# A change to a kernel

A Trainium2 kernel in Tile for eight cores. Each change is traced through the code before it is run; then its result is given, and at the end why.

## The inputs

From the reference program:

~~~python
D_MODEL = 1024
BATCH = 1
SEQ = 512
DEPTH = 2
GRID_W = 64
CTX_LEN = 256
N_MIXERS = 2
HGRN_HEAD_DIM = 128
HGRN_HEADS = D_MODEL // HGRN_HEAD_DIM
CHUNK = 64
CONV_WIDTH = 3
D_FF = 4 * D_MODEL
N_REC_LAYERS = (DEPTH + N_MIXERS - 1) // N_MIXERS
N_CONV_LAYERS = DEPTH // N_MIXERS
EPS = 1e-6
kernel_name = 'hybrid_hgrn2_shortconv_dit'
_first_inputs = setup_float32
_narrow_inputs = setup_float32
_drawn_inputs = setup_float32
def setup_float32(seed: int = 0) -> dict:
    key = jax.random.key(0)
    ks = jax.random.split(key, 19)
    nrm = jax.random.normal
    f32 = jnp.float32
    d = D_MODEL
    return {
        'x': nrm(ks[0], (BATCH, SEQ, d), f32),
        'c': nrm(ks[1], (BATCH, d), f32),
        'ctx': nrm(ks[2], (BATCH, CTX_LEN, d), f32),
        'c_ctx': nrm(ks[3], (d,), f32),
        'ada_w': nrm(ks[4], (DEPTH, d, 6 * d), f32) * (0.5 * d ** -0.5),
        'ada_b': 0.02 * nrm(ks[5], (DEPTH, 6 * d), f32),
        'norm1': 1.0 + 0.02 * nrm(ks[6], (DEPTH, d), f32),
        'norm2': 1.0 + 0.02 * nrm(ks[7], (DEPTH, d), f32),
        'norm_f': 1.0 + 0.02 * nrm(ks[8], (d,), f32),
        'mlp_w1': nrm(ks[9], (DEPTH, d, D_FF), f32) * d ** -0.5,
        'mlp_w2': nrm(ks[10], (DEPTH, D_FF, d), f32) * D_FF ** -0.5,
        'hgrn_w_in': nrm(ks[11], (N_REC_LAYERS, d, 5 * d), f32) * d ** -0.5,
        'hgrn_lb': nrm(ks[12], (2, N_REC_LAYERS, d), f32),
        'hgrn_gnorm': 1.0 + 0.02 * nrm(ks[13], (N_REC_LAYERS, d), f32),
        'hgrn_w_out': nrm(ks[14], (N_REC_LAYERS, d, d), f32) * d ** -0.5,
        'conv_w_in': nrm(ks[15], (N_CONV_LAYERS, d, 3 * d), f32) * d ** -0.5,
        'conv_w': nrm(ks[16], (N_CONV_LAYERS, CONV_WIDTH, d), f32) * CONV_WIDTH ** -0.5,
        'conv_b': 0.02 * nrm(ks[17], (N_CONV_LAYERS, d), f32),
        'conv_w_out': nrm(ks[18], (N_CONV_LAYERS, d, d), f32) * d ** -0.5,
    }
def setup_float32(seed=0):
    import zlib
    import numpy as np
    out = dict(_first_inputs(seed))
    spreads = {}
    factors = {}
    for name, (base, spread) in spreads.items():
        noise = np.random.default_rng([zlib.crc32(name.encode()), seed]).standard_normal(out[name].shape)
        drawn = base * np.exp(spread * noise) if base else spread * noise
        out[name] = __import__('jax').numpy.asarray(drawn.astype(out[name].dtype))
    for name, factor in factors.items():
        out[name] = (out[name] * factor).astype(out[name].dtype)
    return out
def setup_float32(seed=0):
    out = dict(_narrow_inputs(seed))
    wider = {'ctx': 12.0,
     'c_ctx': 12.0,
     'norm1': 5.23,
     'norm2': 4.9,
     'norm_f': 3.4,
     'hgrn_gnorm': 12.0,
     'conv_b': 11.34}
    for name, times in wider.items():
        mean = out[name].mean()
        out[name] = (mean + times * (out[name] - mean)).astype(out[name].dtype)
    return out
def setup_float32(seed=0):
    import zlib
    import numpy as np
    out = dict(_drawn_inputs(seed))
    spreads = {}
    factors = {}
    for name, (base, spread) in spreads.items():
        noise = np.random.default_rng([zlib.crc32(name.encode()), seed]).standard_normal(out[name].shape)
        drawn = base * np.exp(spread * noise) if base else spread * noise
        out[name] = __import__('jax').numpy.asarray(drawn.astype(out[name].dtype))
    for name, factor in factors.items():
        out[name] = (out[name] * factor).astype(out[name].dtype)
    return out
def setup_inputs():
    return {k: jnp.asarray(v).astype(jnp.bfloat16) for k, v in setup_float32(0).items()}
~~~

## The kernel

This version passes the check below. Parts that the changes do not touch are left out, as marked.

~~~python
import ml_dtypes
import numpy as np
from concourse import bass, mybir
ALL = ("core_a", "core_b", "hbm")
AF = mybir.ActivationFunctionType
ALU = mybir.AluOpType
BF = mybir.dt.bfloat16
F32 = mybir.dt.float32
I32 = mybir.dt.int32
GROUPS = [list(range(8))]
EPS = 1e-6
NS = 2
T = 512 // NS
def constants():
    t, u = np.arange(128)[:, None], np.arange(128)[None, :]
    h = 64 * (u // 64)
    mats = [
# ... lines 18 to 21 left out
        np.ones((128, 128)),
    ]
    return np.concatenate([np.asarray(m, np.float32) for m in mats], axis=1).astype(ml_dtypes.bfloat16)
def input_shard_spec():
    return {}
def kernel(tc, ins, outs):
# ... lines 28 to 37 left out
    with tc.sbuf_pool(name="w", bufs=1) as wp, \
            tc.psum_pool(name="ps", bufs=8) as pp:
        def psum(name, dt=F32, shape=(128, 512)):
            return pp.tile(list(shape), dt, name=name, tag="ps")
        ga_cm = tc.sbuf_pool(name="gla", bufs=1)
        ap = ga_cm.__enter__()
        cc = wp.tile([128, 2, 8], BF, name="cc")
        nc.sync.dma_start(out=cc[:, 0, :], in_=ins["c"][0].rearrange("(p k) -> p k", k=8))
        nc.sync.dma_start(out=cc[:, 1, :], in_=ins["c_ctx"].rearrange("(p k) -> p k", k=8))
        ada0 = wp.tile([128, 8, 256], BF, name="ada0")
        nc.sync.dma_start(out=ada0[:], in_=ins["ada_w"][0].rearrange("(p k) n -> p k n", k=8)[:, :, bass.ds(pid * 256, 256)])
        cst = wp.tile([128, 8, 128], BF, name="cst")
        nc.sync.dma_start(out=cst[:].rearrange("p a b -> p (a b)"), in_=nc.inline_tensor(constants(), name="consts")[:, :])
        ident, ones = cst[:, 0, :], cst[:, 7, :]
# ... lines 52 to 58 left out
        vec = wp.tile([128, 40], BF, name="vec")
        vf = wp.tile([128, 40], F32, name="vf")
        with nc.allow_non_contiguous_dma("per-partition parameters"):
            nc.scalar.dma_start(out=vec[:, 0:2], in_=ins["ada_b"][0][bass.ds(pid * 256, 256)].rearrange("(j p) -> p j", p=128))
            nc.scalar.dma_start(out=vec[:, 32:40], in_=ins["norm1"][0].rearrange("(k p) -> p k", p=128))
        nc.scalar.preload_act_table_set("natural_log_exp_and_others")
        epst = wp.tile([128, 1], F32, name="epst")
        nc.vector.memset(epst[:], EPS)
        zer = wp.tile([128, 64], BF, name="zer")
        nc.vector.memset(zer[:], 0.0)
        scs, q1z = [], []
        for d in range(2):
            sc = wp.tile([128, 4, 128], BF, name=f"scs{d}")
            nc.gpsimd.memset(sc[:], 0.0)
            scs.append(sc)
            qz = wp.tile([128, 8, 64], BF, name=f"q1z{d}")
            nc.gpsimd.memset(qz[:], 0.0)
            q1z.append(qz)
        sil_e = wp.tile([128, 16], F32, name="sil_e")
        sil_l = wp.tile([128, 16], F32, name="sil_l")
        nc.scalar.activation(sil_e[:], cc[:].rearrange("p w k -> p (w k)"), AF.Exp, scale=-1.0)
        nc.scalar.activation(sil_l[:], sil_e[:], AF.Ln, bias=1.0)
        nc.scalar.activation(sil_e[:], sil_l[:], AF.Exp, scale=-1.0)
        sil = wp.tile([128, 8, 2], BF, name="sil")
        nc.vector.tensor_tensor(out=sil[:].rearrange("p k w -> p w k"), in0=cc[:],
                                in1=sil_e[:].rearrange("p (w k) -> p w k", w=2), op=ALU.mult)
        nc.vector.tensor_copy(vf[:, 0:2], vec[:, 0:2])
        psa = psum("psa", shape=(128, 2, 2))
# ... lines 87 to 89 left out
        own1 = wp.tile([128, 2, 2], F32, name="own1")
        own1_i = nc.vector.tensor_tensor(out=own1[:], in0=psa[:], in1=vf[:, 0:2].unsqueeze(2).broadcast_to([128, 2, 2]), op=ALU.add)
        all1 = wp.tile([128, 8, 4], F32, name="all1")
        with tc.collective(replica_groups=GROUPS, shared_outs=[all1[:]], sems=1) as col:
            inc = col.remote_dma_broadcast_einops(all1[:], own1[:].rearrange("p a b -> p (a b)"), remote_sem=col.sems[0], repeat="R p f -> S p R f")
            col.wait_inc(col.sems[0], inc, acquire=[all1[:]])
        all1t = all1[:].rearrange("p r (j w) -> p (r j) w", w=2)
        am = wp.tile([128, 8, 2], F32, name="am")
        nc.vector.scalar_tensor_tensor(out=am[:], in0=all1t[:, 8:16, :], scalar=1.0,
                                       in1=vec[:, 32:40].unsqueeze(2).broadcast_to([128, 8, 2]), op0=ALU.add, op1=ALU.mult)
        win = wp.tile([128, 8, 5, 128], BF, name="win")
# ... lines 101 to 103 left out
        adaR = [wp.tile([128, 8, 512], BF, name="adaR0"), wp.tile([128, 8, 768], BF, name="adaR1")]
        for l in range(2):
            n = (512, 768)[l]
            src = ins["ada_w"][l].rearrange("(p k) n -> p k n", k=8)[:, :, bass.ds(pid * n + 2048 * (1 - l), n)]
            for i in range(2 + l):
                ks = slice(4 * i, 4 * i + 4) if l == 0 else slice((0, 3, 6)[i], (3, 6, 8)[i])
                nc.sync.dma_start(out=adaR[l][:, ks, :], in_=src[:, ks, :])
        with nc.allow_non_contiguous_dma("per-partition parameters"):
            for o, i in (
                (vec[:, 2:6], ins["ada_b"][0][bass.ds(pid * 512 + 2048, 512)].rearrange("(j p) -> p j", p=128)),
                (vec[:, 6:12], ins["ada_b"][1][bass.ds(pid * 768, 768)].rearrange("(j p) -> p j", p=128)),
                (vec[:, 12:14].unsqueeze(2), ins["norm1"].rearrange("l (r p) -> p l r", p=128)[:, :, bass.ds(pid, 1)]),
                (vec[:, 14:16].unsqueeze(2), ins["norm2"].rearrange("l (r p) -> p l r", p=128)[:, :, bass.ds(pid, 1)]),
                (vec[:, 16:19].unsqueeze(2), ins["conv_w"][0].rearrange("l (r p) -> p l r", p=128)[:, :, bass.ds(pid, 1)]),
                (vec[:, 19:20], ins["conv_b"][0].rearrange("(r p) -> p r", p=128)[:, bass.ds(pid, 1)]),
                (vec[:, 20:21], ins["hgrn_gnorm"][0].rearrange("(r p) -> p r", p=128)[:, bass.ds(pid, 1)]),
                (vec[:, 21:22], ins["norm_f"].rearrange("(r p) -> p r", p=128)[:, bass.ds(pid, 1)]),
            ):
                nc.sync.dma_start(out=o, in_=i)
        nc.gpsimd.tensor_copy(vf[:, 2:22], vec[:, 2:22])
        xo = wp.tile([128, 4, 128], BF, name="xo")
        nc.sync.dma_start(out=xo[:], in_=xsrc[:, :, own])
        def load(name, shape, pairs):
            tl = wp.tile(shape, BF, name=name)
            for o, i in pairs(tl):
                nc.sync.dma_start(out=o, in_=i)
            return tl
        wo = load("wo", [128, 8, 128], lambda tl: [(tl[:], ins["hgrn_w_out"][0].rearrange("(k p) n -> p k n", p=128)[:, :, own])])
        def load_mlp(l):
            w1 = load(f"w1_{l}", [128, 8, 512], lambda tl: [
                (tl[:, 4 * i:4 * i + 4, :], ins["mlp_w1"][l].rearrange("(k p) n -> p k n", p=128)[:, 4 * i:4 * i + 4, bass.ds(pid * 512, 512)])
                for i in range(2)])
            w2 = load(f"w2_{l}", [128, 4, 1024], lambda tl: [
                (tl[:, 2 * i:2 * i + 2, :], ins["mlp_w2"][l][bass.ds(pid * 512, 512), :].rearrange("(k p) n -> p k n", p=128)[:, 2 * i:2 * i + 2, :])
                for i in range(2)])
            return w1, w2
        mlp_w = [load_mlp(0)]
        cin = load("cin", [128, 8, 3, 128], lambda tl: [
            (tl[:, :, j, :], ins["conv_w_in"][0].rearrange("(k p) (j n) -> p k j n", p=128, j=3)[:, :, j, own]) for j in range(3)])
        cwo = load("cwo", [128, 8, 128], lambda tl: [(tl[:], ins["conv_w_out"][0].rearrange("(k p) n -> p k n", p=128)[:, :, own])])
        mlp_w.append(load_mlp(1))
        ss = wp.tile([128, 6], F32, name="ss")
        rst = wp.tile([128, 6], F32, name="rst")
        hT = ap.tile([128, 8, 768], BF, name="hT")
        for i in range(3):
            for t in range(2 * i, 2 * i + 2):
                junk = ap.tile([128, 1024], BF, name="junk", bufs=2)
                if t % 2 == 0:
                    nc.scalar.activation(junk[:], xt[:, t, :], AF.Square, accum_out=ss[:, t:t + 1])
                else:
                    nc.vector.scalar_tensor_tensor(out=junk[:], in0=xt[:, t, :], scalar=1.0, in1=xt[:, t, :],
                                                   op0=ALU.mult, op1=ALU.mult, accum_out=ss[:, t:t + 1])
            sl = slice(2 * i, 2 * i + 2)
            nc.scalar.activation(rst[:, sl], ss[:, sl], AF.Ln, scale=1.0 / 1024, bias=epst[:])
            nc.scalar.activation(rst[:, sl], rst[:, sl], AF.Exp, scale=-0.5)
            for t in range(2 * i, 2 * i + 2):
                nc.vector.tensor_scalar(out=xt[:, t, :], in0=xt[:, t, :], scalar1=rst[:, t:t + 1], scalar2=None, op0=ALU.mult)
            for g in range(2):
                pt = psum("pt", dt=BF, shape=(128, 4, 256))
                for dt in range(4):
                    for t in range(2):
                        nc.tensor.transpose(pt[:, dt, 128 * t:128 * t + 128], xt[:, 2 * i + t, 128 * (4 * g + dt):128 * (4 * g + dt) + 128], ident)
                o = hT[:, 4 * g:4 * g + 4, 256 * i:256 * i + 256]
                if g == 0:
                    nc.scalar.activation(o, pt[:], AF.Copy)
                else:
                    nc.vector.tensor_copy(o, pt[:])
        for lo, hi, w in ((0, 512, 0), (512, 768, 1)):
            for dt in range(8):
                nc.vector.tensor_scalar(out=hT[:, dt, lo:hi], in0=hT[:, dt, lo:hi], scalar1=am[:, dt, w:w + 1],
                                        scalar2=all1t[:, dt, w:w + 1], op0=ALU.mult, op1=ALU.add)
        gn = ap.tile([128, 6, 2, 128], BF, name="gn")
        kk = ap.tile([128, 6, 2, 128], BF, name="kk")
        for i in range(3):
            pz = psum("pz", shape=(128, 2, 256))
            for t in range(2):
                tok = slice(256 * i + 128 * t, 256 * i + 128 * t + 128)
                for k in range(8):
                    nc.tensor.matmul(pz[:, t, :], lhsT=hT[:, k, tok], rhs=win[:, k, 0:2, :].rearrange("p j n -> p (j n)"), start=k == 0, stop=k == 7)
            e = ap.tile([128, 2, 256], F32, name="ze", bufs=2)
            nc.scalar.activation(e[:], pz[:], AF.Exp, scale=-1.0)
            g = gn[:, 2 * i:2 * i + 2, :, :].rearrange("p t d n -> p t (d n)")
            nc.scalar.activation(g, e[:], AF.Ln, bias=1.0)
            nc.scalar.activation(e[:], g, AF.Exp, scale=-1.0)
            nc.vector.tensor_scalar(out=kk[:, 2 * i:2 * i + 2, :, :].rearrange("p t d n -> p t (d n)"), in0=e[:],
                                    scalar1=-1.0, scalar2=1.0, op0=ALU.mult, op1=ALU.add)
        def swish(j, name):
            px = psum(name + "x")
            for k in range(8):
                nc.tensor.matmul(px[:], lhsT=win[:, k, j, :], rhs=hT[:, k, 0:512], start=k == 0, stop=k == 7)
            e = ap.tile([128, 512], F32, name=name + "e")
            nc.scalar.activation(e[:], px[:], AF.Exp, scale=-1.0)
            nc.scalar.activation(e[:], e[:], AF.Ln, bias=1.0)
            s = ap.tile([128, 512], BF, name=name + "s")
            nc.scalar.activation(s[:], e[:], AF.Exp, scale=-1.0)
            o = ap.tile([128, 512], BF, name=name + "o")
# ... lines 200 to 205 stand in the diff
            for i, t in enumerate(tiles):
                for k in range(8):
                    nc.tensor.matmul(pv[:, i, :], lhsT=hT[:, k, 128 * t:128 * t + 128], rhs=win[:, k, 2, :], start=k == 0, stop=k == 7)
            nc.vector.tensor_copy(vT[:, tiles[0]:tiles[-1] + 1, :], pv[:])
        psr = psum("psr", shape=(128, 10))
        for j in range(10):
            w = adaR[0][:, :, 128 * j:128 * j + 128] if j < 4 else adaR[1][:, :, 128 * (j - 4):128 * (j - 4) + 128]
            for k in range(8):
                nc.tensor.matmul(psr[:, j:j + 1], lhsT=w[:, k, :], rhs=sil[:, k, 0:1], start=k == 0, stop=k == 7)
        own2 = wp.tile([128, 10], F32, name="own2")
        nc.vector.tensor_tensor(out=own2[:], in0=psr[:], in1=vf[:, 2:12], op=ALU.add)
        all2a = wp.tile([128, 8, 4], F32, name="all2a")
        all2b = wp.tile([128, 8, 6], F32, name="all2b")
        with tc.collective(replica_groups=GROUPS, shared_outs=[all2a[:], all2b[:]], sems=1) as col:
            inc = col.remote_dma_broadcast_einops(all2a[:], own2[:, 0:4], remote_sem=col.sems[0], repeat="R p f -> S p R f")
            inc += col.remote_dma_broadcast_einops(all2b[:], own2[:, 4:10], remote_sem=col.sems[0], repeat="R p f -> S p R f")
            col.wait_inc(col.sems[0], inc, acquire=[all2a[:], all2b[:]])
        fa = all2a[:].rearrange("p r j -> p (r j)")
        fb = all2b[:].rearrange("p r j -> p (r j)")
        mods = wp.tile([128, 10], F32, name="mods")
        nc.vector.tensor_copy(mods[:, 0:4].unsqueeze(2), fa.rearrange("p (j r) -> p j r", r=8)[:, :, bass.ds(pid, 1)])
        nc.vector.tensor_copy(mods[:, 4:10].unsqueeze(2), fb.rearrange("p (j r) -> p j r", r=8)[:, :, bass.ds(pid, 1)])
        scl = wp.tile([128, 3], F32, name="scl")
        for i, (j, n) in enumerate(((2, 14), (5, 13), (8, 15))):
            nc.vector.tensor_scalar(out=scl[:, i:i + 1], in0=mods[:, j:j + 1], scalar1=1.0, scalar2=vf[:, n:n + 1], op0=ALU.add, op1=ALU.mult)
        shf = wp.tile([128, 3, 8], BF, name="shf")
        for i, src in enumerate((fa[:, 8:16], fb[:, 0:8], fb[:, 24:32])):
            nc.vector.tensor_copy(shf[:, i, :], src)
        def shift_bias(i, w, n, name):
            pb = psum(name, shape=(128, n))
            for j in range(n):
                for k in range(8):
                    nc.tensor.matmul(pb[:, j:j + 1], lhsT=w(k, j), rhs=shf[:, i, k:k + 1], start=k == 0, stop=k == 7)
            b = wp.tile([128, n], F32, name=name + "b")
            nc.vector.tensor_copy(b[:], pb[:])
            return b
        po = psum("po")
        nc.vector.memset(po[:], 0.0)
        pec = psum("pec", shape=(128, 2, 2, 128))
        for d in range(2):
            first, second = (4, 5) if d == 0 else (5, 4)
            nc.tensor.matmul(pec[:, d, first - 4, :], lhsT=RM[d], rhs=gn[:, first, d, :], start=True, stop=False)
            nc.tensor.matmul(pec[:, d, first - 4, :], lhsT=ones, rhs=gn[:, second, d, :], start=False, stop=True)
            nc.tensor.matmul(pec[:, d, second - 4, :], lhsT=RM[d], rhs=gn[:, second, d, :], start=True, stop=True)
        Ec = ap.tile([128, 2, 2, 128], BF, name="Ec")
        nc.scalar.activation(Ec[:], pec[:], AF.Exp, scale=-1.0)
        k2c = ap.tile([128, 2, 2, 128], BF, name="k2c")
        nc.vector.tensor_tensor(out=k2c[:], in0=Ec[:], in1=kk[:, 4:6, :, :].rearrange("p t d n -> p d t n"), op=ALU.mult)
        for d in range(2):
            early, late = (0, 64) if d == 0 else (64, 0)
            mid, last = (31, 127) if d == 0 else (32, 0)
            order = [0, 1, 2, 3] if d == 0 else [3, 2, 1, 0]
            pd, pc, pe = psum(f"pd{d}", shape=(128, 4, 128)), psum(f"pc{d}", shape=(128, 4, 128)), psum(f"pe{d}", shape=(128, 4, 128))
            for t in range(4):
                nc.tensor.matmul(pd[:, t, :], lhsT=gn[:, t, d, :], rhs=RD[d], start=True, stop=True)
                nc.tensor.matmul(pc[:, t, :], lhsT=gn[:, t, d, :], rhs=RC[d], start=True, stop=True)
                nc.tensor.matmul(pe[:, t, :], lhsT=RM[d], rhs=gn[:, t, d, :], start=True, stop=True)
            pkt = psum(f"pkt{d}", dt=BF, shape=(128, 4, 128))
            for t in range(4):
                nc.tensor.transpose(pkt[:, t, :], kk[:, t, d, :], ident)
            A1 = ap.tile([128, 4, 128], BF, name=f"A1{d}")
            A2 = ap.tile([128, 4, 128], BF, name=f"A2{d}")
            Aq = ap.tile([128, 4, 128], BF, name=f"Aq{d}")
            Ak = ap.tile([128, 4, 128], BF, name=f"Ak{d}")
            nc.scalar.activation(A2[:], pd[:], AF.Exp)
            nc.scalar.activation(A1[:], pd[:], AF.Exp, scale=-1.0)
            nc.scalar.activation(Ak[:], pe[:], AF.Exp, scale=-1.0)
            nc.scalar.activation(Aq[:], pc[:], AF.Exp, scale=-1.0)
            dec = ap.tile([128, 2, 4], F32, name=f"dec{d}")
            nc.vector.tensor_copy(dec[:, 0, :].unsqueeze(2), pc[:, :, last:last + 1])
            nc.vector.tensor_copy(dec[:, 1, :].unsqueeze(2), pc[:, :, early + mid - 0:early + mid + 1])
            nc.vector.tensor_tensor(out=dec[:, 1, :].unsqueeze(2), in0=pc[:, :, late + mid:late + mid + 1], in1=dec[:, 1, :].unsqueeze(2), op=ALU.subtract)
            nc.scalar.activation(dec[:], dec[:], AF.Exp, scale=-1.0)
            k1 = ap.tile([128, 4, 128], BF, name=f"k1{d}")
            nc.vector.tensor_tensor(out=k1[:], in0=pkt[:], in1=A2[:], op=ALU.mult)
            q3 = qs[:].rearrange("p (t s) -> p t s", s=128)
            q1 = ap.tile([128, 4, 128], BF, name=f"q1{d}")
            nc.vector.tensor_tensor(out=q1[:], in0=q3, in1=A1[:], op=ALU.mult)
            hz = slice(32, 64) if d == 0 else slice(0, 32)
            q1v = q1[:].rearrange("p t (h s) -> p (t h) s", s=64)
            nc.vector.tensor_copy(q1z[d][:, :, hz], q1v[:, :, hz])
            ko = ap.tile([128, 4, 64], BF, name=f"ko{d}")
            nc.vector.tensor_tensor(out=ko[:], in0=k1[:, :, early:early + 64], in1=dec[:, 1, :].unsqueeze(2).broadcast_to([128, 4, 64]), op=ALU.mult)
            k2 = ap.tile([128, 4, 128], BF, name=f"k2{d}")
            nc.vector.tensor_tensor(out=k2[:], in0=kk[:, 0:4, d, :], in1=Ak[:], op=ALU.mult)
            q2 = ap.tile([128, 4, 128], BF, name=f"q2{d}")
            nc.vector.tensor_tensor(out=q2[:], in0=q3, in1=Aq[:], op=ALU.mult)
            psc = psum(f"psc{d}", shape=(128, 4, 128))
            for t in range(4):
                for half in range(2):
                    for b in range(2):
                        r = 64 * half + 32 * b
                        cs = slice(64 * half, 64 * half + 64)
                        rhs = q1[:, t, cs] if b == d else q1z[d][:, 2 * t + half, :]
                        nc.tensor.matmul(psc[r:r + 32, t, cs], lhsT=k1[:, t, r:r + 32], rhs=rhs, start=True, stop=True, tile_position=(0, r))
                es, ls = slice(early, early + 64), slice(late, late + 64)
                nc.tensor.matmul(psc[es, t, ls], lhsT=ko[:, t, :], rhs=q1[:, t, ls], start=True, stop=True, tile_position=(0, early))
                nc.tensor.matmul(psc[ls, t, es], lhsT=k1[:, t, ls], rhs=zer[:], start=True, stop=True, tile_position=(0, late))
            nc.vector.copy_predicated(out=scs[d][:], mask=RC[d].bitcast(mybir.dt.uint16).unsqueeze(1).broadcast_to([128, 4, 128]), data=psc[:])
            pu = psum(f"pu{d}", shape=(128, 4, 128))
            for i in range(2):
                nc.tensor.matmul(pu[:, 0, :], lhsT=k2c[:, d, i, :], rhs=vT[:, 4 + i, :], start=i == 0, stop=i == 1)
            for i in range(3):
                nc.tensor.matmul(pu[:, 1 + i, :], lhsT=k2[:, order[i], :], rhs=vT[:, order[i], :], start=True, stop=True)
            S = ap.tile([128, 4, 128], F32, name=f"S{d}")
            Sb = ap.tile([128, 4, 128], BF, name=f"Sb{d}")
            nc.vector.tensor_copy(S[:, 0, :], pu[:, 0, :])
            for i in range(4):
                if i < 3:
                    nc.vector.scalar_tensor_tensor(out=S[:, i + 1, :], in0=S[:, i, :], scalar=dec[:, 0, order[i]:order[i] + 1],
                                                   in1=pu[:, i + 1, :], op0=ALU.mult, op1=ALU.add)
                nc.gpsimd.tensor_copy(Sb[:, i, :], S[:, i, :])
            for t in range(4):
# ... lines 319 to 342 stand in the diff
            return full
        with tc.high_priority():
            of = [gather("of", ob[:, T * s:T * s + T], s) for s in range(NS)]
        xT = wp.tile([128, 512], F32, name="xT")
        pxo = psum("pxo", dt=BF, shape=(128, 512))
# ... lines 348 to 367 stand in the diff
                nc.tensor.matmul(pr[:], lhsT=ones[0:8, :], rhs=allp[:, i * T:i * T + T], start=i == 0, stop=i == 1)
            r = ap.tile([128, T], F32, name="rstd", bufs=3)
# ... lines 370 to 385 stand in the diff
        def residual(st, ps, g, name, s):
            n = ap.tile([128, T], F32, name=f"{name}{s}")
# ... lines 388 to 443 stand in the diff
            for j in (2, 1, 0):
                pj = psum("pj", shape=(128, T))
                linear(pj[:], lambda k: cin[:, k, j, :], [full[:, k, :] for k in range(8)])
                us[j] = ap.tile([128, T], F32, name=f"cu{j}", bufs=2)
                nc.vector.tensor_tensor(out=us[j][:], in0=pj[:], in1=r[:], op=ALU.mult)
            nc.scalar.activation(us[2][:], us[2][:], AF.Identity, bias=b[:, 2:3])
            R = T // 64
            cx = ap.tile([128, R, 66], F32, name="cx", bufs=2)
            nc.gpsimd.memset(cx[:], 0.0)
            v3 = lambda t: t[:].rearrange("p (r w) -> p r w", w=64)
            nc.vector.scalar_tensor_tensor(out=cx[:, :, 1:65], in0=v3(us[1]), scalar=b[:, 1:2], in1=v3(us[2]), op0=ALU.add, op1=ALU.mult)
            y = ap.tile([128, R, 64], F32, name="cy", bufs=2)
            nc.scalar.activation(y[:], cx[:, :, 1:65], AF.Identity, scale=vf[:, 17:18], bias=vf[:, 19:20])
            nc.vector.scalar_tensor_tensor(out=y[:], in0=cx[:, :, 0:64], scalar=vf[:, 16:17], in1=y[:], op0=ALU.mult, op1=ALU.add)
            nc.vector.scalar_tensor_tensor(out=y[:], in0=cx[:, :, 2:66], scalar=vf[:, 18:19], in1=y[:], op0=ALU.mult, op1=ALU.add)
            z = ap.tile([128, T], BF, name="cz", bufs=2)
            nc.vector.scalar_tensor_tensor(out=v3(z), in0=v3(us[0]), scalar=b[:, 0:1], in1=y[:], op0=ALU.add, op1=ALU.mult)
            st["zf"] = gather("zf", z[:], s)
        def conv_out(s, st):
# ... lines 463 to 525 stand in the diff
~~~

## The check

Each version is built for the chip and then run in the instruction-level simulator with its race detector on. The run must end, and the outputs must be finite and agree with the reference within bounds. A version can fail by a data race, a semaphore race, a deadlock, NaN or inf, wrong values, a read of memory that it has not written, or a refusal by the build. The simulator fills memory that was never written with NaN and refuses most reads of bytes that still belong to an earlier tile. Tile gives a tile its slot at its first write; tiles of one tag take their slots in the order in which the code first writes them, while other ready work may be reordered; a deadlock over slots is found when the kernel is built.

## Change 1, to the kernel above

~~~diff
--- before.py
+++ after.py
@@ -200,6 +200,9 @@
             nc.vector.tensor_tensor(out=o[:], in0=px[:], in1=s[:], op=ALU.mult)
             return o
         qs = swish(3, "q")
+        gs = swish(4, "g")
+        gsn = ap.tile([128, 512], BF, name="gsn")
+        nc.vector.tensor_scalar(out=gsn[:], in0=gs[:], scalar1=vf[:, 20:21], scalar2=None, op0=ALU.mult)
         vT = ap.tile([128, 6, 128], BF, name="vT")
         for half, tiles in enumerate(([0, 1, 2, 3], [4, 5])):
             pv = psum(f"pv{half}", shape=(128, len(tiles), 128))
@@ -319,24 +322,24 @@
                 nc.tensor.matmul(po[:, 128 * t:128 * t + 128], lhsT=vT[:, t, :], rhs=scs[d][:, t, :], start=False, stop=False, skip_group_check=True)
             for i, t in enumerate(order):
                 nc.tensor.matmul(po[:, 128 * t:128 * t + 128], lhsT=Sb[:, i, :], rhs=q2[:, t, :], start=False, stop=d == 1, skip_group_check=True)
-        gs = swish(4, "g")
-        osq = ap.tile([128, 512], BF, name="osq")
-        nc.scalar.activation(osq[:], po[:], AF.Square)
-        pm = psum("pm")
-        nc.tensor.matmul(pm[:], lhsT=ones, rhs=osq[:], start=True, stop=True)
-        ors = ap.tile([128, 512], F32, name="ors")
-        nc.scalar.activation(ors[:], pm[:], AF.Ln, scale=1.0 / 128, bias=epst[:])
-        nc.scalar.activation(ors[:], ors[:], AF.Exp, scale=-0.5)
-        nc.vector.tensor_tensor(out=ors[:], in0=po[:], in1=ors[:], op=ALU.mult)
         ob = wp.tile([128, 512], BF, name="ob")
         for s in range(NS):
             sl = slice(T * s, T * s + T)
-            nc.vector.scalar_tensor_tensor(out=ob[:, sl], in0=ors[:, sl], scalar=vf[:, 20:21], in1=gs[:, sl], op0=ALU.mult, op1=ALU.mult)
+            osq = ap.tile([128, T], BF, name="osq", bufs=2)
+            nc.scalar.activation(osq[:], po[:, sl], AF.Square)
+            pm = psum("pm", shape=(128, T))
+            nc.tensor.matmul(pm[:], lhsT=ones, rhs=osq[:], start=True, stop=True)
+            og = ap.tile([128, T], F32, name="og", bufs=2)
+            nc.vector.tensor_tensor(out=og[:], in0=po[:, sl], in1=gsn[:, sl], op=ALU.mult)
+            ors = ap.tile([128, T], F32, name="ors", bufs=2)
+            nc.scalar.activation(ors[:], pm[:], AF.Ln, scale=1.0 / 128, bias=epst[:])
+            nc.scalar.activation(ors[:], ors[:], AF.Exp, scale=-0.5)
+            nc.vector.tensor_tensor(out=ob[:, sl], in0=og[:], in1=ors[:], op=ALU.mult)
         ga_cm.__exit__(None, None, None)
         st_cm = tc.sbuf_pool(name="streams", bufs=1, reuse_waits="tile")
         ap = st_cm.__enter__()
         def gather(name, src, s):
-            full = ap.tile([128, 8, T], BF, name=f"{name}{s}")
+            full = ap.tile([128, 8, T], BF, name=f"{name}{s}", tag=f"full{1 if name == 'of' else 2}{s}")
             with tc.collective(replica_groups=GROUPS, shared_outs=[full[:]], sems=1, stream=f"s{s}") as col:
                 inc = col.remote_dma_broadcast_einops(full[:], src, remote_sem=col.sems[0], repeat="R p f -> S p R f")
                 col.wait_inc(col.sems[0], inc, acquire=[full[:]])
@@ -348,20 +351,25 @@
         for t in range(4):
             nc.tensor.transpose(pxo[:, 128 * t:128 * t + 128], xo[:, t, :], ident)
         nc.scalar.activation(xT[:], pxo[:], AF.Copy)
-        bias = [shift_bias(0, lambda k, j: mlp_w[0][0][:, k, 128 * j:128 * j + 128], 4, "bm0"), None, None]
+        bias = [shift_bias(0, lambda k, j: mlp_w[0][0][:, k, 128 * j:128 * j + 128], 4, "bm0"),
+                shift_bias(1, lambda k, j: cin[:, k, j, :], 3, "bcv"),
+                shift_bias(2, lambda k, j: mlp_w[1][0][:, k, 128 * j:128 * j + 128], 4, "bm1")]
+        def as_row(cols, name):
+            pw = psum(name + "p", shape=(128, 128))
+            for i in range(len(cols)):
+                nc.tensor.matmul(pw[:], lhsT=cols[i].broadcast_to([128, 128]), rhs=ident, start=i == 0, stop=i == len(cols) - 1)
+            row = wp.tile([128, 128], F32, name=name)
+            nc.scalar.activation(row[:], pw[:], AF.Copy)
+            return row
+        g2s = wp.tile([128, 2], BF, name="g2s")
+        nc.vector.tensor_copy(g2s[:, 0:1], mods[:, 9:10])
+        nc.vector.tensor_tensor(out=g2s[:, 1:2], in0=mods[:, 9:10], in1=g2s[:, 0:1], op=ALU.subtract)
+        g2row = as_row([g2s[:, 0:1], g2s[:, 1:2]], "g2row")
+        nfrow = as_row([vec[:, 21:22]], "nfrow")
         def linear(ps, w, src):
             n = len(src)
             for k in range(n):
                 nc.tensor.matmul(ps, lhsT=w(k), rhs=src[k], start=k == 0, stop=k == n - 1)
-        def sumsq(x, name, s):
-            sq = ap.tile([128, T], BF, name="sq", bufs=2)
-            nc.scalar.activation(sq[:], x, AF.Square)
-            pss = psum("pss", shape=(1, T))
-            nc.tensor.matmul(pss[:], lhsT=ones[:, 0:1], rhs=sq[:], start=True, stop=True)
-            part = ap.tile([1, 2, T], BF, name="sspart", bufs=2)
-            nc.scalar.activation(part[:, 0, :], pss[:], AF.Copy)
-            nc.vector.tensor_tensor(out=part[:, 1, :], in0=pss[:], in1=part[:, 0, :], op=ALU.subtract)
-            return part[:].rearrange("p a t -> p (a t)")
         def rstd_from(allp, name, s):
             pr = psum("pr", shape=(128, T))
             for i in range(2):
@@ -370,16 +378,22 @@
             nc.scalar.activation(r[:], pr[:], AF.Ln, scale=1.0 / 1024, bias=epst[:])
             nc.scalar.activation(r[:], r[:], AF.Exp, scale=-0.5)
             return r
+        def norm_scale(st, i, s):
+            hb = st["hb"] = ap.tile([128, T], BF, name=f"hb{s}", bufs=2)
+            nc.vector.tensor_scalar(out=hb[:], in0=st["x"][:], scalar1=scl[:, i:i + 1], scalar2=None, op0=ALU.mult)
+            sq = st["sq"] = ap.tile([128, T], BF, name=f"sq{s}", bufs=2)
+            nc.scalar.activation(sq[:], st["x"][:], AF.Square)
         def norm_gather(st, i, s):
-            x = st["x"]
-            hb = ap.tile([128, T], BF, name=f"hb{s}", bufs=2)
-            nc.vector.tensor_scalar(out=hb[:], in0=x[:], scalar1=scl[:, i:i + 1], scalar2=None, op0=ALU.mult)
-            part = sumsq(x[:], "n", s)
-            full = ap.tile([128, 8, T], BF, name=f"n{i}{s}")
+            pss = psum("pss", shape=(1, T))
+            nc.tensor.matmul(pss[:], lhsT=ones[:, 0:1], rhs=st["sq"][:], start=True, stop=True)
+            part = ap.tile([1, 2, T], BF, name="sspart", bufs=2)
+            nc.scalar.activation(part[:, 0, :], pss[:], AF.Copy)
+            nc.vector.tensor_tensor(out=part[:, 1, :], in0=pss[:], in1=part[:, 0, :], op=ALU.subtract)
+            full = ap.tile([128, 8, T], BF, name=f"n{i}{s}", tag=f"full{i % 2}{s}")
             allp = ap.tile([8, 2 * T], BF, name=f"n{i}p{s}")
             with tc.collective(replica_groups=GROUPS, shared_outs=[full[:], allp[:]], sems=2, stream=f"s{s}") as col:
-                inc = col.remote_dma_broadcast_einops(full[:], hb[:], remote_sem=col.sems[0], repeat="R p f -> S p R f")
-                inc2 = col.remote_dma_broadcast_einops(allp[:], part, remote_sem=col.sems[1], repeat="R p f -> S (R p) f")
+                inc = col.remote_dma_broadcast_einops(full[:], st["hb"][:], remote_sem=col.sems[0], repeat="R p f -> S p R f")
+                inc2 = col.remote_dma_broadcast_einops(allp[:], part[:].rearrange("p a t -> p (a t)"), remote_sem=col.sems[1], repeat="R p f -> S (R p) f")
                 col.wait_inc(col.sems[0], inc, acquire=[full[:]])
                 col.wait_inc(col.sems[1], inc2, acquire=[allp[:]])
             st["full"], st["allp"] = full, allp
@@ -388,56 +402,77 @@
             r = nc.vector.scalar_tensor_tensor(out=n[:], in0=ps, scalar=g, in1=st["x"][:], op0=ALU.mult, op1=ALU.add)
             st["x"] = n
             return r
-        def mlp_up(l, s, st):
-            full, r = st["full"], rstd_from(st["allp"], "n", s)
-            w1 = mlp_w[l][0]
-            if l == 1 and s == 0:
-                bias[2] = shift_bias(2, lambda k, j: mlp_w[1][0][:, k, 128 * j:128 * j + 128], 4, "bm1")
-            b = bias[0 if l == 0 else 2]
-            hid = st["hid"] = ap.tile([128, 4, T], BF, name=f"hid{s}")
-            for f in range(4):
+        def mlp_up(l, s, st, lo=0, hi=4):
+            if lo == 0:
+                st["r"] = rstd_from(st["allp"], "n", s)
+                st["hid"] = ap.tile([128, 4, T], BF, name=f"hid{s}")
+            full, r, hid, w1, b = st["full"], st["r"], st["hid"], mlp_w[l][0], bias[0 if l == 0 else 2]
+            for f in range(lo, hi):
                 ph = psum("ph", shape=(128, T))
                 linear(ph[:], lambda k: w1[:, k, 128 * f:128 * f + 128], [full[:, k, :] for k in range(8)])
                 u = ap.tile([128, T], BF, name="u", bufs=3)
                 nc.vector.tensor_tensor(out=u[:], in0=ph[:], in1=r[:], op=ALU.mult)
                 nc.scalar.activation(u[:], u[:], AF.Relu, bias=b[:, f:f + 1])
                 nc.vector.tensor_tensor(out=hid[:, f, :], in0=u[:], in1=u[:], op=ALU.mult)
-        def mlp_down(l, s, st, lo=0, hi=8):
-            w2, hid = mlp_w[l][1], st["hid"]
+        def mlp_down(s, st, lo=0, hi=8):
+            w2, hid = mlp_w[0][1], st["hid"]
             if lo == 0:
                 st["part"] = ap.tile([128, 8, T], BF, name=f"part{s}")
             part = st["part"]
-            for dt in range(lo, hi):
-                py = psum("py", shape=(128, T))
-                linear(py[:], lambda k: w2[:, k, 128 * dt:128 * dt + 128], [hid[:, k, :] for k in range(4)])
-                if dt % 2 == 0:
-                    nc.scalar.activation(part[:, dt, :], py[:], AF.Copy)
-                else:
-                    nc.vector.tensor_copy(part[:, dt, :], py[:])
-            if hi < 8:
-                return
-            recv = ap.tile([128, 8, T], BF, name=f"recv{l}{s}")
+            n = 4 if lo == 0 and hi >= 4 else 1
+            for d0 in range(lo, hi, n):
+                n = min(n, hi - d0)
+                pys = [psum("py", shape=(128, T)) for _ in range(n)]
+                for ks in ((0, 1, 2), (3,)):
+                    for i in range(n):
+                        for k in ks:
+                            dt = d0 + i
+                            nc.tensor.matmul(pys[i][:], lhsT=w2[:, k, 128 * dt:128 * dt + 128], rhs=hid[:, k, :], start=k == 0, stop=k == 3)
+                for i in range(n):
+                    if i % 2 == 0:
+                        nc.scalar.activation(part[:, d0 + i, :], pys[i][:], AF.Copy)
+                    else:
+                        nc.vector.tensor_copy(part[:, d0 + i, :], pys[i][:])
+            if hi == 8:
+                send_parts(0, s, st)
+        def send_parts(l, s, st):
+            recv = ap.tile([128, 8, T], BF, name=f"recv{l}{s}", tag=f"recv{s}")
             with tc.collective(replica_groups=GROUPS, shared_outs=[recv[:]], sems=1, stream=f"s{s}") as col:
-                inc = col.remote_dma_broadcast_einops(recv[:], part[:], remote_sem=col.sems[0], rearrange="R p S f -> S p R f")
+                inc = col.remote_dma_broadcast_einops(recv[:], st["part"][:], remote_sem=col.sems[0], rearrange="R p S f -> S p R f")
                 col.wait_inc(col.sems[0], inc, acquire=[recv[:]])
             st["recv"] = recv
-        def reduced(l, s, st):
+        TT = T // 128
+        def mlp_last(s, st, ts):
+            w2, hid = mlp_w[1][1], st["hid"]
+            if ts[0] == 0:
+                st["part"] = ap.tile([128, 8, T], BF, name=f"part{s}")
+            part = st["part"][:].rearrange("p r (t n) -> p r t n", n=128)
+            for t in ts:
+                pys = [psum("pyl", shape=(128, 4, 128)) for _ in range(2)]
+                for ks in ((0, 1, 2), (3,)):
+                    for h in range(2):
+                        for k in ks:
+                            nc.tensor.matmul(pys[h][:].rearrange("p r n -> p (r n)"), lhsT=hid[:, k, 128 * t:128 * t + 128],
+                                             rhs=w2[:, k, 512 * h:512 * h + 512], start=k == 0, stop=k == 3)
+                nc.scalar.activation(part[:, 0:4, t, :], pys[0][:], AF.Copy)
+                nc.vector.tensor_copy(part[:, 4:8, t, :], pys[1][:])
+            if ts[-1] == TT - 1:
+                send_parts(1, s, st)
+        def reduced(st, s):
             px = psum("px", shape=(128, T))
             linear(px[:], lambda k: ident, [st["recv"][:, k, :] for k in range(8)])
-            residual(st, px[:], mods[:, 3:4] if l == 0 else mods[:, 9:10], f"xm{l}", s)
+            residual(st, px[:], mods[:, 3:4], "xm", s)
         def wout(s, st):
             full = of[s]
             py = psum("pyo", shape=(128, T))
             linear(py[:], lambda k: wo[:, k, :], [full[:, k, :] for k in range(8)])
             st["x"] = xT[:, T * s:T * s + T]
             residual(st, py[:], mods[:, 0:1], "x1", s)
-            norm_gather(st, 0, s)
+            norm_scale(st, 0, s)
         def conv_in(s, st):
-            reduced(0, s, st)
-            norm_gather(st, 1, s)
+            reduced(st, s)
+            norm_scale(st, 1, s)
         def conv(s, st):
-            if s == 0:
-                bias[1] = shift_bias(1, lambda k, j: cin[:, k, j, :], 3, "bcv")
             full, r = st["full"], rstd_from(st["allp"], "n", s)
             b = bias[1]
             us = [None] * 3
@@ -463,63 +498,88 @@
             py = psum("pyo", shape=(128, T))
             linear(py[:], lambda k: cwo[:, k, :], [st["zf"][:, k, :] for k in range(8)])
             residual(st, py[:], mods[:, 6:7], "x3", s)
-            norm_gather(st, 2, s)
-        def fin_norm(s, st):
-            reduced(1, s, st)
-            part = sumsq(st["x"][:], "nf", s)
-            allp = ap.tile([8, 2 * T], BF, name=f"nfp{s}")
-            with tc.collective(replica_groups=GROUPS, shared_outs=[allp[:]], sems=1, stream=f"s{s}") as col:
-                inc2 = col.remote_dma_broadcast_einops(allp[:], part, remote_sem=col.sems[0], repeat="R p f -> S (R p) f")
-                col.wait_inc(col.sems[0], inc2, acquire=[allp[:]])
-            st["allp"] = allp
-        def fin_out(s, st):
-            r = rstd_from(st["allp"], "nf", s)
-            yb = ap.tile([128, T], BF, name="yb", bufs=2)
-            nc.vector.scalar_tensor_tensor(out=yb[:], in0=st["x"][:], scalar=vf[:, 21:22], in1=r[:], op0=ALU.mult, op1=ALU.mult)
-            n = T // 128
-            py = psum("pyt", dt=BF, shape=(128, n, 128))
-            for t in range(n):
-                nc.tensor.transpose(py[:, t, :], yb[:, 128 * t:128 * t + 128], ident)
-            yt = ap.tile([128, n, 128], BF, name="yt", bufs=2)
-            nc.vector.tensor_copy(yt[:], py[:])
-            full = ap.tile([128, n, 8, 128], BF, name=f"yfull{s}")
+            norm_scale(st, 2, s)
+            x3 = ap.tile([128, 2, T], BF, name=f"x3b{s}")
+            nc.scalar.activation(x3[:, 0, :], st["x"][:], AF.Copy)
+            nc.gpsimd.tensor_tensor(out=x3[:, 1, :], in0=st["x"][:], in1=x3[:, 0, :], op=ALU.subtract)
+            st["x3b"] = x3
+        def turn(s, st):
+            p3 = psum("p3", shape=(128, TT, 128))
+            for t in range(TT):
+                for i in range(2):
+                    nc.tensor.matmul(p3[:, t, :], lhsT=st["x3b"][:, i, 128 * t:128 * t + 128], rhs=ident, start=i == 0, stop=i == 1)
+            x3T = st["x3T"] = ap.tile([128, TT, 128], F32, name=f"x3T{s}")
+            nc.scalar.activation(x3T[:], p3[:], AF.Copy)
+        def fin(s, st):
+            px = psum("pxl", shape=(128, TT, 128))
+            linear(px[:].rearrange("p t n -> p (t n)"), lambda k: ident, [st["recv"][:, k, :] for k in range(8)])
+            x4 = ap.tile([128, TT, 128], F32, name="x4", bufs=2)
+            nc.vector.tensor_tensor(out=x4[:], in0=px[:], in1=g2row[:].unsqueeze(1).broadcast_to([128, TT, 128]), op=ALU.mult)
+            nc.vector.tensor_tensor(out=x4[:], in0=x4[:], in1=st["x3T"][:], op=ALU.add)
+            y = ap.tile([128, TT, 130], BF, name=f"y{s}")
+            for t in range(TT):
+                junk = ap.tile([128, 128], F32, name="junk4", bufs=2)
+                nc.scalar.activation(junk[:], x4[:, t, :], AF.Square, accum_out=y[:, t, 128:130].bitcast(F32))
+            nc.vector.tensor_tensor(out=y[:, :, 0:128], in0=x4[:], in1=nfrow[:].unsqueeze(1).broadcast_to([128, TT, 128]), op=ALU.mult)
+            full = ap.tile([128, 8, TT, 130], BF, name=f"yfull{s}")
             with tc.collective(replica_groups=GROUPS, shared_outs=[full[:]], sems=1, stream=f"s{s}") as col:
-                inc = col.remote_dma_broadcast_einops(full[:], yt[:], remote_sem=col.sems[0], repeat="R p t f -> S p t R f")
+                inc = col.remote_dma_broadcast_einops(full[:].rearrange("p r t n -> p r (t n)"), y[:].rearrange("p t n -> p (t n)"),
+                                                      remote_sem=col.sems[0], repeat="R p f -> S p R f")
                 col.wait_inc(col.sems[0], inc, acquire=[full[:]])
-            nc.sync.dma_start(out=out[0, T * s:T * s + T, :].rearrange("(t p) d -> p t d", p=128),
-                              in_=full[:].rearrange("p t r f -> p t (r f)"))
+            sst = ap.tile([128, TT], F32, name="sst", bufs=2)
+            nc.vector.tensor_reduce(out=sst[:], in_=full[:, :, :, 128:130].bitcast(F32).rearrange("p r t o -> p t (r o)"),
+                                    axis=mybir.AxisListType.X, op=ALU.add)
+            nc.scalar.activation(sst[:], sst[:], AF.Ln, scale=1.0 / 1024, bias=epst[:])
+            nc.scalar.activation(sst[:], sst[:], AF.Exp, scale=-0.5)
+            res = ap.tile([128, TT, 8, 128], BF, name=f"res{s}")
+            for t in range(TT):
+                for h in range(2):
+                    rs = slice(4 * h, 4 * h + 4)
+                    if h == 0:
+                        nc.scalar.activation(res[:, t, rs, :], full[:, rs, t, 0:128], AF.Copy, scale=sst[:, t:t + 1])
+                    else:
+                        nc.vector.tensor_scalar(out=res[:, t, rs, :], in0=full[:, rs, t, 0:128], scalar1=sst[:, t:t + 1], scalar2=None, op0=ALU.mult)
+                (nc.sync if t % 2 == 0 else nc.scalar).dma_start(out=out[0, T * s + 128 * t:T * s + 128 * t + 128, :],
+                                                                 in_=res[:, t, :, :].rearrange("p r f -> p (r f)"))
         def fill(n):
             pf = psum("fill")
             for _ in range(n):
                 nc.tensor.matmul(pf[:], lhsT=ident, rhs=cst[:, 0:4, :].rearrange("p a b -> p (a b)"), start=True, stop=True)
         a, b = {}, {}
         with tc.manual_schedule(engines={mybir.EngineType.PE}):
-            fill(6)
+            fill(8)
             wout(0, a)
             wout(1, b)
-            fill(6)
-            mlp_up(0, 0, a)
-            mlp_down(0, 0, a)
+            norm_gather(a, 0, 0)
+            fill(3)
+            mlp_up(0, 0, a, 0, 1)
+            norm_gather(b, 0, 1)
+            mlp_up(0, 0, a, 1, 4)
+            mlp_down(0, a)
             mlp_up(0, 1, b)
             conv_in(0, a)
-            mlp_down(0, 1, b)
+            mlp_down(1, b, 0, 4)
+            norm_gather(a, 1, 0)
+            mlp_down(1, b, 4, 6)
             conv(0, a)
+            mlp_down(1, b, 6, 8)
+            fill(6)
+            conv_in(1, b)
+            conv_out(0, a)
+            norm_gather(b, 1, 1)
+            norm_gather(a, 2, 0)
             fill(2)
-            conv_in(1, b)
-            fill(4)
-            conv_out(0, a)
             conv(1, b)
-            fill(2)
             mlp_up(1, 0, a)
-            mlp_down(1, 0, a, 0, 2)
             conv_out(1, b)
-            mlp_down(1, 0, a, 2, 8)
-            fill(2)
+            turn(0, a)
+            mlp_last(0, a, [0])
+            norm_gather(b, 2, 1)
+            mlp_last(0, a, [1])
             mlp_up(1, 1, b)
-            fin_norm(0, a)
-            mlp_down(1, 1, b)
-            fin_out(0, a)
-            fill(4)
-            fin_norm(1, b)
-            fin_out(1, b)
+            turn(1, b)
+            fin(0, a)
+            mlp_last(1, b, [0, 1])
+            fill(6)
+            fin(1, b)
         st_cm.__exit__(None, None, None)
~~~

### Trace

1. The hunks, in diff order.
   - `swish(4, "g")` moves up and `gsn` [128,512] BF is new.
   - Output norm: split per stream, with `osq`, `og`, `ors` at bufs=2 and `pm` [128,T].
   - `gather`: takes tag `full1{s}` for `of` and `full2{s}` for `zf`.
   - Biases: all three built early. `as_row`, `g2s`, `g2row`, `nfrow` are new and `sumsq` is removed.
   - Norm: split into `norm_scale` and `norm_gather`; tags `full{i % 2}{s}`.
   - MLP: `mlp_up` in ranges, `mlp_down` in groups of four banks, `send_parts` with tag `recv{s}`, and `mlp_last` giving token-major output.
   - Tail: `x3b`, `turn`, `fin` with `y` [128,2,130] BF holding fp32 sums, `yfull`, `res`; then a new PE order.

2. Output norm. T = 256, NS = 2. Does `gsn` read something unwritten? `vf[:, 20:21]` comes from `nc.gpsimd.tensor_copy(vf[:, 2:22], vec[:, 2:22])`, earlier in the code. `gs` is the return of `swish`. For s=0, columns 0:256 of `po` are read by ScalarE (Square) and VectorE (`og`), which share a bank; Tile serializes two engines on one bank. `ob = (po*gsn)*rstd` is the old product, reassociated. `pm` has its own bank. Closed, with one extra bf16 rounding.

3. Full tags at bufs=1. For s=0 the slots are full1: `of0`, then n1; full0: n0, then n2; full2: `zf0`.
   - n1 may replace `of0` only after `wout(0, a)`, which comes first in PE order.
   - n2 replaces n0, whose last reader is `mlp_up(0, 0, a, 1, 4)`, also earlier.
   - Could a peer write into a slot still being read here? Each tile is the collective's `shared_outs`, so its slot belongs to the tracked dependencies, and every core issues stream s0 in the same order: of, n0, recv0, n1, zf, n2, recv1, yfull.
   - `recv{s}` is reused after `reduced` has read recv0.
   - No reader is left behind a replacing tile.

4. `norm_scale` / `norm_gather`. `hb` and `sq` are written in `norm_scale` under `st["hb"]` and `st["sq"]`; each later gather reads the current ones. Does any stream call `norm_scale` twice before one gather? a: wout, gather 0, conv_in, gather 1, conv_out, gather 2. b: the same alternation. No. `sspart` (bufs=2) is taken in the order a0, b0, a1, b1, a2, b2, each freed by its send.

5. PE order, as a cycle question.
   - `wout` a and b, then gather a0, then `mlp_up(0,0,a,0,1)`, which waits for n0 of a from all cores, all issued earlier.
   - `conv_in(0,a)` needs recv0 of a, sent by `mlp_down(0,a)` before it.
   - `conv(0,a)` needs gather a1, issued two calls before. `conv_in(1,b)` needs `mlp_down(1,b,6,8)`, before it. `conv_out(0,a)` needs `zf` from `conv(0,a)`. `conv(1,b)` needs gather b1, before it.
   - `mlp_up(1,0,a)` needs gather a2, before it. `mlp_up(1,1,b)` needs gather b2, before it. `fin(0,a)` needs `mlp_last(0,a,[1])`, and `fin(1,b)` needs `mlp_last(1,b,[0,1])`.
   - Every wait points backward.

6. PSUM slots, 8 of one tag, one bank each. `mlp_down(0,a)`: lo=0, hi=8, n=4, so d0 = 0 and 4. Four banks are open, k 0..2 then k=3 in each, so `start` at k=0 acts on a bank holding one group. The 0,4 call has n=4; the 4,6 and 6,8 calls have n=1, covering dt 4 to 7 one at a time. `if hi == 8` sends once. `mlp_last` opens two full banks, 4*128*4 = 2048 bytes each. Drains do not depend on later PE work. No slot cycle.

7. `rstd` (bufs=3). `st["r"]` for a stays live across `mlp_up(0,0,a,0,1)` and `(1,4)`; the next `rstd_from` is b's. Lifetimes never need four. `hid` is one tile per stream and is held in `st`.

8. `as_row`. out[m,n] = sum over k of col[k]*ident[k,n] = col[n], the same on every partition. Is a step-0 stationary operand legal? The operand is a start address with step and count along the partition, [128 partitions, 128 columns], and the Trainium skill puts step 0 inside the fast weight load's range. `g2s` is a high and low bf16 pair of `mods[:, 9:10]`, summed over two matmuls. `nfrow` uses `vec[:, 21:22]`, the loaded `norm_f`. Both are read in `fin` as broadcast rows. Correct.

9. `mlp_last` and the exchange. For t=1, lhsT `hid[:, k, 128:256]` gives rows as tokens and 512 columns as d. `part[:, 0:4, t, :]` and `part[:, 4:8, t, :]` put core r's 128 dims at [p, r, t, n]. `rearrange="R p S f -> S p R f"` sends slice S to core S; there `recv[p, R, (t n)]` summed over R is the token-major own slice. `part{s}` of layer 1 replaces layer 0's after its send. Shapes agree.

10. `turn`. `x3b` holds high and low parts of x3, dims by tokens. `p3[:, t, :]` is [token, dim], two accumulating matmuls per t. The start at t=1 clears the bank's bits only after the t=0 group is finished, so t=0 data stays. The subtraction on GpSimd has SBUF operands only. The residual then reads `x3T` with the same (t, n) order as `px`.

11. The sums packed into `y`. `accum_out=y[:, t, 128:130].bitcast(F32)` starts at byte 260*t+256 for t = 0, 1: 256 and 516, both multiples of 4. The row of 260 BF goes whole, since columns 0:128 and 128:130 are both written for both t. In `full` the fp32 steps are 130 for r and 65 for t, both whole. Could the fp32 low half, seen as bf16, be a NaN pattern? Yes, for some values, but the only instruction touching those bytes as BF is the remote copy, with equal dtypes on both sides; arithmetic reads them as F32 through `bitcast(F32)`. Whether a finiteness check looks at copied BF data is not shown. `(r o)` merges r with a size-1 dimension, which loses no addressing. A small residual risk remains in the bitcast and merge forms.

12. `fin` arithmetic. `sst` sums 8 cores' squares over 128 dims each, /1024, then Ln and Exp -0.5. `y` carries x4*norm_f in bf16, `res` multiplies by `sst`, split as ScalarE r 0..3 and VectorE r 4..7 for each t. The DMA to rows T*s+128*t+p matches the token order of step 9, and columns r*128+f match the dims. Extra bf16 rounding is one step.

13. Space. The streams pool changes by: fulls 40 KiB to 24 KiB, `recv` 16 to 8, `nfp` 2 and `xm1` 2 gone, `yb` and `yt` about 2 gone. It gains `x3b` 2, `x3T` 2, `x4` 2, `y` 1, `junk4` 1, `res` 8, `sq` 1. Net it shrinks. `gla` grows by about 3 KiB (`gsn` 1, `og` 2) and, summed from the printed tiles, is well under `streams`. `wp` gains about 1 KiB for the two rows. No overflow shown.

14. Moved reads and output DMAs. `shift_bias(1, ...)` and `(2, ...)` read `cin` and `mlp_w[1][0]`, loaded above, and `shf` rows 1 and 2, written before. Each final DMA reads `res[:, t, :, :]` after both halves; Tile supplies that wait.

15. Weighing. No race, cycle or wrong index was found. The riskiest new access is the fp32 sum inside the BF row `y`, closed by the aligned offset 256 + 260*t, the row step of 130, and the `bitcast(F32)` read in `tensor_reduce`. The remaining doubt is a builder or simulator check on those views. The forecast is a pass.

Verdict before the run: it passes the check (chance of passing: 72 in 100).

### Result

The version produced NaN or inf.

~~~text
concourse.bass_interp.WorkerFailure: Worker process crashed during simulation: 2 (exit code 1), 3 (exit code 1), 6 (exit code 1), 7 (exit code 1)
Worker 2 raised bass_rust.NonfiniteError: y0_1637 has 1 nan elements, 0.0030048076923076925%
(The other workers' errors are in this exception's `raised`, and on stderr.)
~~~

## Trying a fix

Step 11 named this case: the half-word NaN pattern. `y0_1637` is stream 0's `y`; one NaN in its 128*260 = 33280 bf16 elements is 0.0030048%, found on worker 2. The sums must travel as finite bf16 values, here a high and low pair.

~~~diff
--- before.py
+++ after.py
@@ -518,7 +518,10 @@
             nc.vector.tensor_tensor(out=x4[:], in0=x4[:], in1=st["x3T"][:], op=ALU.add)
             y = ap.tile([128, TT, 130], BF, name=f"y{s}")
+            ssq = ap.tile([128, TT], F32, name="ssq4", bufs=2)
             for t in range(TT):
                 junk = ap.tile([128, 128], F32, name="junk4", bufs=2)
-                nc.scalar.activation(junk[:], x4[:, t, :], AF.Square, accum_out=y[:, t, 128:130].bitcast(F32))
+                nc.scalar.activation(junk[:], x4[:, t, :], AF.Square, accum_out=ssq[:, t:t + 1])
+            nc.vector.tensor_copy(y[:, :, 128:129], ssq[:].unsqueeze(2))
+            nc.vector.tensor_tensor(out=y[:, :, 129:130], in0=ssq[:].unsqueeze(2), in1=y[:, :, 128:129], op=ALU.subtract)
             nc.vector.tensor_tensor(out=y[:, :, 0:128], in0=x4[:], in1=nfrow[:].unsqueeze(1).broadcast_to([128, TT, 128]), op=ALU.mult)
             full = ap.tile([128, 8, TT, 130], BF, name=f"yfull{s}")
@@ -528,6 +531,8 @@
                 col.wait_inc(col.sems[0], inc, acquire=[full[:]])
             sst = ap.tile([128, TT], F32, name="sst", bufs=2)
-            nc.vector.tensor_reduce(out=sst[:], in_=full[:, :, :, 128:130].bitcast(F32).rearrange("p r t o -> p t (r o)"),
+            sst2 = ap.tile([128, TT, 2], F32, name="sst2", bufs=2)
+            nc.vector.tensor_reduce(out=sst2[:], in_=full[:, :, :, 128:130].rearrange("p r t o -> p t o r"),
                                     axis=mybir.AxisListType.X, op=ALU.add)
+            nc.vector.tensor_tensor(out=sst[:].unsqueeze(2), in0=sst2[:, :, 0:1], in1=sst2[:, :, 1:2], op=ALU.add)
             nc.scalar.activation(sst[:], sst[:], AF.Ln, scale=1.0 / 1024, bias=epst[:])
             nc.scalar.activation(sst[:], sst[:], AF.Exp, scale=-0.5)
~~~

Every column of `y` now holds a rounded finite value, so no half-word of an fp32 sum reaches the send. The pair keeps about 16 bits of each sum, ample for the bf16 output. The send keeps its size and semaphore count. New tiles add well under 1 KiB per partition. The remaining risks are the strided four-dimensional reduce and a later fault that the crash hid; both look small. Chance of passing: 88 in 100.

The patched version passed the check.

The pass confirms that the fp32 bits in the bf16 row tripped the check; the patched version was not run on a chip. The patch only quiets the check. It gives up full fp32 sums and puts two more VectorE instructions before the send. "The sums must travel as finite bf16 values" is too strong: declaring `y` and `full` as F32 is another place to mend.

## Why change 1 failed

The lower half of an fp32 word is 16 mantissa bits. As bf16 it is NaN for 254 of 65536 patterns, about 1 in 258. Before the change, `sumsq` split each sum into a finite bf16 pair in `part`, and `fin_norm` sent that pair.

On a chip the copy keeps the dtype and the sums are read back as F32, so only the checker objects.

The trace in hindsight. Step 11 went wrong. It asked "Could the fp32 low half, seen as bf16, be a NaN pattern?", answered "Yes, for some values", then let the matter drop because arithmetic reads those bytes as F32 and "Whether a finiteness check looks at copied BF data is not shown". The check's own list names "NaN or inf" as a failure apart from wrong values, and the tile is declared BF. It also never counted: 128 partitions times 2 values of `t` give 256 sums per core and stream, so about one NaN pattern is expected in each, and a run over eight cores and two streams almost surely meets one.

Step 15 repeated the slip by resting on alignment, the row step and the `bitcast(F32)` read, none of which bears on how the stored bytes look as BF. The byte offsets 256 and 516 were right. The patched version passed, so no second fault was hidden behind this one.

To carry over. When a change packs fp32 words into a bf16 tile, read the low 16 bits as bf16 and count how many words there are; at about 1 in 258 each, a few hundred are enough to trip a finiteness check that reads those bytes as bf16. Sending each sum as a high and low pair of finite bf16 values does not have this problem, nor does packing finite bf16 pairs into an fp32 tile.
